# A change to a kernel

A Trainium2 kernel in raw Bass. Each change is traced through the code before it is run; then its result is given, and at the end why.

## The inputs

From the reference program:

~~~python
D_MODEL = 2048
BATCH = 1
SEQ = 256
DEPTH = 1
CHUNK = 64
Q_BLOCK = 128
MIX_WIDTH = D_MODEL
ATTN_WIDTH = MIX_WIDTH // 2
RET_WIDTH = MIX_WIDTH - ATTN_WIDTH
ATTN_HEADS = 8
HEAD_DIM = ATTN_WIDTH // ATTN_HEADS
KV_HEADS = 2
KV_WIDTH = KV_HEADS * HEAD_DIM
IDX_HEADS = 16
IDX_DIM = 64
TOPK_MAX = 256
RET_HEADS = 8
RET_DK = RET_WIDTH // RET_HEADS
RET_DV = RET_WIDTH // RET_HEADS
ROT_BASE = 10000.0
N_GROUPS = 4
EXPERTS_PER_GROUP = 8
N_EXPERTS = N_GROUPS * EXPERTS_PER_GROUP
TOP_EXPERTS = 2
EXPERT_FF = D_MODEL // 4
EPS = 1e-6
IN_SPLITS = (ATTN_WIDTH, KV_WIDTH, KV_WIDTH,
             IDX_HEADS * IDX_DIM, IDX_DIM, IDX_HEADS,
             RET_WIDTH, RET_WIDTH, RET_WIDTH, RET_WIDTH)
IN_WIDTH = sum(IN_SPLITS)
kernel_name = "hybrid_dsa_retention_hmoe"
_drawn_inputs = setup_inputs
def setup_inputs(seed: int = 0) -> dict:
    key = jax.random.key(seed)
    ks = jax.random.split(key, 16)
    f32 = jnp.float32
    def nrm(k, shape, fan_in):
        return jax.random.normal(k, shape, f32) * (fan_in ** -0.5)
    def gain(k, shape):
        return 1.0 + 0.01 * jax.random.normal(k, shape, f32)
    return {
        "x": jax.random.normal(ks[0], (BATCH, SEQ, D_MODEL), f32),
        "norm1_g": gain(ks[1], (DEPTH, D_MODEL)),
        "w_in": nrm(ks[2], (DEPTH, D_MODEL, IN_WIDTH), D_MODEL),
        "q_norm_g": gain(ks[3], (DEPTH, HEAD_DIM)),
        "k_norm_g": gain(ks[4], (DEPTH, HEAD_DIM)),
        "idx_k_ln_w": gain(ks[5], (DEPTH, IDX_DIM)),
        "idx_k_ln_b": 0.01 * jax.random.normal(ks[6], (DEPTH, IDX_DIM), f32),
        "ret_norm_g": gain(ks[7], (DEPTH, RET_WIDTH)),
        "w_out": nrm(ks[8], (DEPTH, MIX_WIDTH, D_MODEL), MIX_WIDTH),
        "norm2_g": gain(ks[9], (DEPTH, D_MODEL)),
        "w_group": nrm(ks[10], (DEPTH, D_MODEL, N_GROUPS), D_MODEL),
        "w_router": nrm(ks[11], (DEPTH, N_GROUPS, D_MODEL, EXPERTS_PER_GROUP), D_MODEL),
        "w1": nrm(ks[12], (DEPTH, N_EXPERTS, D_MODEL, EXPERT_FF), D_MODEL),
        "w3": nrm(ks[13], (DEPTH, N_EXPERTS, D_MODEL, EXPERT_FF), D_MODEL),
        "w2": nrm(ks[14], (DEPTH, N_EXPERTS, EXPERT_FF, D_MODEL), EXPERT_FF),
    }
def setup_inputs(seed=0):
    import zlib
    import numpy as np
    out = dict(_drawn_inputs(seed))
    spreads = {}
    factors = {'q_norm_g': 5.297,
     'k_norm_g': 6.074,
     'idx_k_ln_b': 4.309,
     'ret_norm_g': 4.447,
     'norm2_g': 3.047}
    for name, (base, spread) in spreads.items():
        noise = np.random.default_rng([zlib.crc32(name.encode()), seed]).standard_normal(out[name].shape)
        drawn = base * np.exp(spread * noise) if base else spread * noise
        out[name] = __import__('jax').numpy.asarray(drawn.astype(out[name].dtype))
    for name, factor in factors.items():
        out[name] = (out[name] * factor).astype(out[name].dtype)
    return out
~~~

## The kernel

This version passes the check below. Parts that the changes do not touch are left out, as marked.

~~~python
import math
from contextlib import ExitStack
import numpy as np
import concourse.bass as bass
from concourse import mybir
F32 = mybir.dt.float32
F32R = mybir.dt.float32r
I32 = mybir.dt.int32
U32 = mybir.dt.uint32
ALU = mybir.AluOpType
ACT = mybir.ActivationFunctionType
AX = mybir.AxisListType.X
P = 128
SEQ, D = 256, 2048
TH = SEQ // P
C = D // P
# ... lines 17 to 26 left out
NB = 512
# ... lines 28 to 31 left out
TEAM = P // SLOTS
PAIRS = TEAM // 2
WIDE = FF // 2
TEAMS = EXPERTS // TEAM
# ... lines 36 to 40 left out
OUT_ORDER = ([(nb, e) for half in range(2) for nb in range(2) for e in range(4 * half, 4 * half + 4)]
             + [(nb, e) for nb in range(2, OUT_BLOCKS) for e in range(BLOCK_UNITS)])
UNITS = UNITS_IN + len(OUT_ORDER)
FLAT_FREE = 65
OUT_DONE = [UNITS_IN + OUT_ORDER.index((nb, BLOCK_UNITS - 1)) + 1 for nb in range(OUT_BLOCKS)]
RAW = 4
SPLIT = 4
NARROW = UNITS - 8
X_PARTS = TH
RING, EXTRA = 8, 4
UP_CHUNKS, DOWN_CHUNKS = 4 * TEAM, 2 * TEAM
TEAM_CHUNKS = UP_CHUNKS + DOWN_CHUNKS
LAST_GROUP = TEAM_CHUNKS - TEAM
LAST_PIECES = [(0, 2, 0, 2), (0, 1, 2, 2), (1, 1, 2, 2)]
STORES = [(0, 2), (2, 1), (3, 1)]
IDENT, BEFORE, ONES, COS, SIN, REL, IOTA = 0, 128, 256, 384, 512, 640, 896
GID = IOTA + SEQ + 8
CONSTS = GID + EXPERTS
SSQ, RSTD, QKS, QKR, MU, VAR, M8, NEG, SUM, RCP, RETS, RETR, EPS_AT, SSQ2, RSTD2, SLOT_RSTD = (
# ... lines 60 to 70 stand in the diff
    return 3 if slot % 2 == 0 else 1
def first_landed(k):
    earlier = (*range(RING), *range(RING + EXTRA, k + 1))
    return 16 * sum(first_parts(i) for i in earlier if (first_slot(i) if i < RING else i % RING) == chunk_slot(k))
def chunk_landed(k):
    slot = chunk_slot(k)
    before = k // RING if slot % 2 == 0 else 0
    return 16 * (FIRST_FILLS[slot] - fills(slot) + before + 1)
def build(nc, x, norm1_g, w_in, q_norm_g, k_norm_g, idx_k_ln_w, idx_k_ln_b, ret_norm_g, w_out,
          norm2_g, w_group, w_router, w1, w3, w2, consts, out):
    ctx = ExitStack()
    with ctx:
        def sb(name, shape, dt=F32):
            return ctx.enter_context(nc.sbuf_tensor(name, shape, dt))
        def sem(name):
            return ctx.enter_context(nc.semaphore(name))
        base = (nc.sbuf_base + 31) // 32 * 32
        ring = sb("ring", [P, RING, 4096])
# ... lines 89 to 115 left out
        g2_col = sb("g2_col", [P, C])
        g2_gate = sb("g2_gate", [P, C])
        place = sb("place", [P, 4096])
        ps = ctx.enter_context(nc.psum_tensor("ps", [P, 8, 512], F32))
        proj = flat[:, :].rearrange("p (t n) -> p t n", t=TH)
        ident = const[:, IDENT:IDENT + P]
        before = const[:, BEFORE:BEFORE + P]
# ... lines 123 to 128 left out
        extra = [xs_flat, spare[0], spare[1], place[:, :]]
# ... lines 130 to 180 left out
        h_e = side_buf[:, 4096:6144].rearrange("p (c s) -> p c s", c=C)
        y_sb = side_buf[:, 0:2048]
        pick_p = const[:, COS:COS + 256].rearrange("p (t e s) -> p t e s", t=TH, e=TEAM)
# ... lines 184 to 186 left out
        hm = side_buf[:, 2816:3328]
        hm_T = side_buf[:, 3328:3840].rearrange("p (j s) -> p j s", j=J)
        def hm_lhsT(m, j):
            at = SLOTS * (2 * (m % 2) + j // 2)
            return hm_T[:, 2 * (m // 2) + j % 2, at:at + SLOTS]
        out_t = out.rearrange("b (t p) d -> p (b t) d", p=P)
        x_t = x.rearrange("b (t p) d -> p (b t) d", p=P)
        w_in_v = w_in.rearrange("l (c p) n -> p (l c) n", p=P)
        w_out_v = w_out.rearrange("l (c p) n -> p (l c) n", p=P)
        w1_v = w1.rearrange("l e (p c) f -> (l e) p (c f)", c=C)
        w3_v = w3.rearrange("l e (p c) f -> (l e) p (c f)", c=C)
        w2_v = w2.rearrange("l e (h p s) n -> (l e) h p (s n)", h=2, s=2)
        z_done = sem("z_done")
        extra_landed = [sem(f"extra_landed{i}") for i in range(EXTRA)]
        landed = [sem(f"landed{i}") for i in range(RING)]
        x_in = [sem(f"x_in{i}") for i in range(X_PARTS)]
        ident_in, const_in, g1_in, gains_in = sem("ident_in"), sem("const_in"), sem("g1_in"), sem("gains_in")
# ... lines 204 to 210 stand in the diff
        unit_used = sem("unit_used")
        z_turned = sem("z_turned")
        zT_hi_done, zT_lo_done = sem("zT_hi_done"), sem("zT_lo_done")
        zT_by_act, zT_by_dve = sem("zT_by_act"), sem("zT_by_dve")
        warmed, ssq_done, root_done, rstd_ready = sem("warmed"), sem("ssq_done"), sem("root_done"), sem("rstd_ready")
        evacuated = sem("evacuated")
        qk_ssq, qk_root, qk_done = sem("qk_ssq"), sem("qk_root"), sem("qk_done")
        qk_squared, qk_scaled = sem("qk_squared"), sem("qk_scaled")
        ik_var, ik_root = sem("ik_var"), sem("ik_root")
        eps_set = sem("eps_set")
        index_ready, rotated = sem("index_ready"), sem("rotated")
        bank_full, act_freed, dve_freed = sem("bank_full"), sem("act_freed"), sem("dve_freed")
        relu_read = sem("relu_read")
        scored, exp_done, prob_ready = sem("scored"), sem("exp_done"), sem("prob_ready")
        decay_ready, inner_ready = sem("decay_ready"), sem("inner_ready")
        ret_ssq, ret_root, ret_ready = sem("ret_ssq"), sem("ret_root"), sem("ret_ready")
        x2_done, first_half_done = sem("x2_done"), sem("first_half_done")
# ... lines 228 to 234 left out
        pick_ready, gather_done, h_e_ready = sem("pick_ready"), sem("gather_done"), sem("h_e_ready")
# ... lines 236 to 242 left out
        units = [(th, pair) for th in range(TH) for pair in range(HEADS // 2)]
        def s(*us):
            return [("s", u, "dve") for u in us]
        def a(kind, *what):
            return [(kind, w, "act") for w in what]
        uses = a("gr", 0) + a("ik", 0) + a("iq", 0, 1, 2, 3)
        uses += a("dots", *[(0, jj, par) for jj in range(2) for par in range(2)])
        uses += a("dots", *[(1, jj, par) for jj in range(4) for par in range(2)])
        uses += a("ak", 0) + a("aq", 0, 1, 2, 3) + s(0, 1) + a("pt", 0, 1) + s(2, 3)
        uses += a("o", 0, 1) + a("pt", 2, 3) + a("o", 2, 3) + s(4, 5) + a("pt", 4, 5) + s(6, 7)
        uses += a("o", 4, 5) + a("pt", 6, 7) + a("o", 6, 7)
        uses += a("rq", 0, 1, 2, 3) + a("rk", 0, 1, 2, 3)
        uses += [("rs", hh, "inner") for hh in range(HEADS)] + a("ro", 0, 1, 2, 3)
        uses += [("rt", k, "dve") for k in range(4)]
        number = {(kind, what): n for n, (kind, what, _) in enumerate(uses)}
        rt_turned = number[("rt", 3)] + 1
        def freed(n):
            who = uses[n][2]
            signal = {"act": act_freed, "dve": dve_freed, "inner": inner_ready}[who]
# ... lines 262 to 267 stand in the diff
            return IN_BLOCKS[pos]
        def unit(u):
            if u >= UNITS_IN:
                nb, e = OUT_ORDER[u - UNITS_IN]
                return BLOCKS + nb, (2 * e, 2 * e + 1), NB
            pos, e = u // BLOCK_UNITS, u % BLOCK_UNITS
            return pos, (2 * e, 2 * e + 1), block_cols(pos)[1]
        def split_slot(u):
            return u % SPLIT if u < NARROW else u % 2
        def split(part, u):
            at = part[split_slot(u) // 2] + split_slot(u) % 2 * 1024
            return w_split[:, at:at + 2 * unit(u)[2]]
        def raw(u):
            n = 2 * unit(u)[2]
            at = u // 2 % RAW * 2048 + u % 2 * n
            return raw_buf[:, at:at + n]
        def width(th):
# ... lines 285 to 287 left out
        def _(sp):
            def load_x(th):
                sp.dma_start(xs[:, th, :], x_t[:, th, :]).then_inc(x_in[th], 16)
            sp.dma_start(ident, consts[:, IDENT:IDENT + P]).then_inc(ident_in, 16)
            load_x(0)
            load_x(1)
            def load(k, number, dst=None, signal=None):
                if k < UP_CHUNKS:
                    pair, up, half, m = k // 8, k // 4 % 2, k // 2 % 2, k % 2
                    expert = bass.ds(number * TEAM + 2 * pair + m, 1)
                    src = (w3_v if up else w1_v)[expert, :, half * 4096:(half + 1) * 4096]
                else:
                    half, m = (k - UP_CHUNKS) // TEAM, k % TEAM
                    src = w2_v[bass.ds(number * TEAM + m, 1), half]
                if dst is None:
                    dst, signal = ring[:, chunk_slot(k), :], landed[chunk_slot(k)]
                sp.dma_start(dst, src.rearrange("o p n -> (o p) n")).then_inc(signal, 16)
            def load_matrix(k, number):
                pair, up, m = k // 8, k // 4 % 2, k // 2 % 2
                src = (w3_v if up else w1_v)[bass.ds(number * TEAM + 2 * pair + m, 1)]
# ... lines 308 to 322 stand in the diff
                else:
                    load(k, 0, extra[k - RING][:, 0:4096], extra_landed[k - RING])
            for q in range(UNITS // 2):
                if q == 5:
                    for dst, src in ((gain_q, q_norm_g), (gain_k, k_norm_g), (ln_w, idx_k_ln_w), (ln_b, idx_k_ln_b)):
                        sp.dma_start(dst, src.partition_broadcast(P).rearrange("p l n -> p (l n)")).then_inc(gains_in, 16)
                    sp.dma_start(gr_rows[:, :], ret_norm_g.rearrange("l (h d) -> (l h) d", d=HD)).then_inc(ret_gain_in, 16)
                    sp.dma_start(const[:, P:CONSTS], consts[:, P:CONSTS]).then_inc(const_in, 16)
                if q == 40:
                    load_first(11)
                if q == 63:
                    sp.wait_ge(ret_ready, 2)
                    sp.dma_start(g2_col[:, :], norm2_g.rearrange("l (p c) -> p (l c)", c=C)).then_inc(g2_in, 16)
                    sp.dma_start(g2_gate[:, :].rearrange("p (q c) -> p q c", q=4),
                                 norm2_g.rearrange("l (q p c) -> p (l q) c", q=4, c=4)).then_inc(g2_in, 16)
                    sp.dma_start(stage_g.rearrange("p (q n) -> p q n", q=4),
                                 w_group.rearrange("l (q p c) g -> p (l q) (c g)", q=4, c=4)).then_inc(router_in, 16)
# ... lines 340 to 342 left out
                if q >= RAW:
                    sp.wait_ge(lo_done, 2 * (q - RAW) + 2)
                at = raw_buf[:, q % RAW * 2048:(q % RAW + 1) * 2048]
                if 2 * q >= UNITS_IN:
                    nb, e = OUT_ORDER[2 * q - UNITS_IN]
                    src, c, col, n = w_out_v, 2 * e, nb * NB, NB
                else:
                    col, n = block_cols(q // 4)
                    src, c = w_in_v, q % 4 * 4
                if q == 0:
                    sp.dma_start(at[:, 0:2 * n].rearrange("p (c n) -> p c n", c=2),
                                 src[:, c:c + 2, col:col + n]).then_inc(raw_first, 16)
                    sp.dma_start(at[:, 2 * n:4 * n].rearrange("p (c n) -> p c n", c=2),
                                 src[:, c + 2:c + 4, col:col + n]).then_inc(raw_landed[0], 16)
                else:
                    sp.dma_start(at[:, 0:4 * n].rearrange("p (c n) -> p c n", c=4),
                                 src[:, c:c + 4, col:col + n]).then_inc(raw_landed[q % RAW], 16)
# ... lines 360 to 366 stand in the diff
                    load_matrix(k, number)
            def team(it, number):
                matrices(it, number)
                for k in range(UP_CHUNKS, TEAM_CHUNKS):
                    sp.wait_ge(ring_used, it * TEAM_CHUNKS + (k - RING + 1))
                    load(k, number)
            def last_team(it):
                matrices(it, TEAMS - 1)
                for k in range(UP_CHUNKS, LAST_GROUP):
                    sp.wait_ge(ring_used, it * TEAM_CHUNKS + (k - RING + 1))
                    load(k, TEAMS - 1)
                for i, (j, rows, n, count) in enumerate(LAST_PIECES):
                    for m in range(TEAM):
                        k = LAST_GROUP + m
                        if i == 0:
                            sp.wait_ge(ring_used, it * TEAM_CHUNKS + (k - RING + 1))
                        src = w2_v[(TEAMS - 1) * TEAM + m, 1].rearrange("p (s n) -> p s n", s=2)
                        dst = ring[:, chunk_slot(k), :].rearrange("p (s n) -> p s n", s=2)
                        cols = slice(n * NB, (n + count) * NB)
                        sp.dma_start(dst[:, j:j + rows, cols], src[:, j:j + rows, cols]).then_inc(piece_in[i], 16)
                for n, count in STORES:
                    sp.wait_ge(added, it * 8 + (16 + TH * (n + count)))
                    cols = slice(n * NB, (n + count) * NB)
                    sp.dma_start(out_t[:, :, cols], xs[:, :, cols]).then_inc(stored, 16)
            def load_residual_place(cols):
                src = w1_v[2, :, 0:4096].rearrange("p (t n) -> p t n", t=TH)
                sp.dma_start(xs[:, :, cols], src[:, :, cols]).then_inc(extra_landed[0], 16)
            sp.wait_ge(z_done, OUT_BLOCKS)
            sp.wait_ge(z_turned, 8 + OUT_BLOCKS)
            sp.wait_ge(ssq_done, TH + OUT_BLOCKS)
            load_residual_place(slice(0, D // 2))
            sp.wait_ge(unit_used, NARROW)
            load_first(9)
# ... lines 400 to 434 stand in the diff
            with sp.Fori(1, TEAMS - 1) as it:
                team(it, it)
            sp.wait_ge(flag_ready, 1)
            over = sp.value_load(flag[0:1, 0:1], min_val=0, max_val=1)
            with sp.If(over > 0):
                team(TEAMS - 1, TEAMS - 1)
                with sp.Fori(1, PASSES - 1) as pass_:
                    with sp.Fori(0, TEAMS) as number:
                        team(pass_ * TEAMS + number, number)
                with sp.Fori(0, TEAMS - 1) as number:
                    team(number + (PASSES - 1) * TEAMS, number)
                last_team(PASSES * TEAMS - 1)
            with sp.Else():
                last_team(TEAMS - 1)
            sp.wait_ge(stored, 16 * len(STORES))
        @block.gpsimd
        def _(pool):
# ... lines 452 to 480 left out
            pool.wait_ge(ring_used, 3 * TEAM)
# ... lines 482 to 485 left out
        def _(act):
            def norm_root(dst, src, n, signal):
                nc.scalar.activation(dst, src, ACT.Sqrt, bias=st[:, EPS_AT:EPS_AT + 1], scale=1.0 / n).then_inc(signal, 1)
# ... lines 489 to 494 left out
            def round_z(k):
                act.wait_ge(z_turned, k + 1)
                for c in (2 * k, 2 * k + 1):
                    nc.scalar.activation(zhi(c), ps[:, k, c % 2 * 256:(c % 2 + 1) * 256],
                                         ACT.Copy, scale=g_col[:, c:c + 1]).then_inc(zT_hi_done, 1)
# ... lines 500 to 502 left out
            def round_unit(u):
# ... lines 504 to 509 left out
                elif u >= SPLIT:
                    act.wait_ge(unit_used, u - SPLIT + 1)
                nc.scalar.copy(split(W_HI, u), raw(u)).then_inc(hi_done, 1)
            def evacuate(pos):
                col, n = block_cols(pos)
                act.wait_ge(unit_used, BLOCK_UNITS * (pos + 1))
                for th in range(TH):
                    nc.scalar.activation(proj[:, th, col:col + n], ps[:, 2 * (pos % 2) + th, 0:n],
                                         ACT.Silu if col >= RG else ACT.Copy,
                                         scale=st[:, RSTD + th:RSTD + th + 1]).then_inc(evacuated, 1)
            def take(kind, what, dst, extra=None, func=None):
                act.wait_ge(bank_full, number[(kind, what)] + 1)
                if extra is not None:
                    act.wait_ge(*extra)
                src = bank(kind, what)
                src = src[:, 0:dst.shape[-1]] if len(dst.shape) == 2 else src
                if func is None:
                    nc.scalar.copy(dst, src).then_inc(act_freed, 1)
                else:
                    nc.scalar.activation(dst, src, func).then_inc(act_freed, 1)
# ... lines 530 to 555 left out
            def decays(*hs):
                for hh in hs:
                    if hh >= 4:
                        act.wait_ge(inner_ready, hh - 3)
                    nc.scalar.activation(decay[:, hh % 4, :], const[:, REL:REL + 256], ACT.Exp,
                                         scale=LOG_GAMMA[hh]).then_inc(decay_ready, 1)
            def square_x2(nb):
                for th in range(TH):
                    act.wait_ge(x2_done, 2 * nb + th + 1)
                    i = 2 * nb + th
                    if nb < OUT_BLOCKS - 2:
                        src, dst = xs[:, th, nb * NB:(nb + 1) * NB], half_buf[:, nb * 1024:nb * 1024 + NB]
                    else:
                        act.wait_ge(z_done, 2 * nb + th + 1)
                        src = z_block(th, nb)
                        dst = side_buf[:, 4096:4096 + NB].rearrange("p (c i) -> p c i", c=C)
                    nc.scalar.activation(dst, src, ACT.Square,
# ... lines 573 to 579 left out
            for u in range(UNITS):
# ... lines 581 to 674 left out
                if u == 120:
                    for k in range(4):
                        act.wait_ge(bank_full, number[("rt", k)] + 1)
                        for h in (2 * k, 2 * k + 1):
                            c = HEADS + h
                            nc.scalar.activation(zhi(c), bank("rt", k)[:, h % 2 * 256:(h % 2 + 1) * 256],
                                                 ACT.Copy, scale=gr_col[:, h:h + 1]).then_inc(rt_hi, 1)
                for nb in range(OUT_BLOCKS - 1):
                    if u == OUT_DONE[nb] + 4 and nb < OUT_BLOCKS - 2:
                        square_x2(nb)
                    if u == OUT_DONE[nb] + 6:
                        copy_zT(nb)
            act.wait_ge(logits_turned, 1)
            nc.scalar.copy(turned_logits, ps[:, 5, 128:128 + SEQ]).then_inc(turned_read, 1)
            copy_zT(OUT_BLOCKS - 1)
            act.wait_ge(unit_used, UNITS)
            square_x2(OUT_BLOCKS - 2)
            square_x2(OUT_BLOCKS - 1)
            nc.scalar.activation(st[:, RSTD:RSTD + 1], st[:, EPS_AT:EPS_AT + 1], ACT.Sqrt).then_inc(warmed, 1)
            act.wait_ge(rstd_ready, 2)
            norm_root(st[:, RSTD2:RSTD2 + TH], st[:, RSTD2:RSTD2 + TH], D, root_done)
            def gathered(g, js=range(4)):
                for j in js:
                    act.wait_ge(gather_done, g * 4 + (j + 1))
                    for cc in range(4):
                        c = 4 * j + cc
                        last = nc.scalar.activation(h_e[:, c, :], ps[:, 2 + j % 2, cc * P:(cc + 1) * P], ACT.Copy,
# ... lines 702 to 708 stand in the diff
                                     accum_out=small[:, th, 1:2]).then_inc(g_expd, 1)
            for th in range(TH):
                nc.scalar.activation(small[:, th, 3:4], top8[:, th, 1, 1:2], ACT.Exp, bias=small[:, th, 2:3],
                                     scale=st[:, RSTD2 + th:RSTD2 + th + 1]).then_inc(e_expd, 1)
            gathered(0, (2, 3))
            def slot_rstd(it):
                act.wait_ge(gather_done, it * 4 + 4)
                nc.scalar.copy(st[:, SLOT_RSTD:SLOT_RSTD + PAIRS], ps[:, 7, 0:PAIRS]).then_inc(slot_rstd_ready, 1)
            slot_rstd(0)
            def activate(it):
                act.wait_ge(slot_rstd_ready, it + 1)
                act.wait_ge(ring_used, it * TEAM_CHUNKS + UP_CHUNKS)
                for a in range(PAIRS):
                    cols = slice(a * WIDE, (a + 1) * WIDE)
                    nc.scalar.activation(e_sb[:, cols], ps[:, 0, cols], ACT.Silu,
                                         scale=st[:, SLOT_RSTD + a:SLOT_RSTD + a + 1]).then_inc(silu_done, 1)
            def turned(it, more=True):
                act.wait_ge(hm_turned, it + 1)
                if more:
                    slot_rstd(it + 1)
                nc.scalar.copy(hm_T.rearrange("p j s -> p (j s)"), ps[:, 2, :]).then_inc(hm_T_ready, 1)
                act.wait_ge(gate_turned, it + 2)
                nc.scalar.copy(gate_T, ps[:, 3, 0:2 * P]).then_inc(gate_T_ready, 1)
            def team(it):
                activate(it)
                gathered(it + 1)
                turned(it)
                act.wait_ge(ring_used, it * TEAM_CHUNKS + TEAM_CHUNKS)
# ... lines 737 to 755 left out
        def _(v):
# ... lines 757 to 998 left out
            def top(th, a, src):
                n = mark(V.max(top8[:, th, a, :], src))
                v.wait_ge(dve_order, n)
                seen[th] = mark(V.max_index(idx8[:, th, a, :], top8[:, th, a, :], src))
# ... lines 1003 to 1040 left out
            def slots(src, g):
                pass_, number = (g >> 3) & (PASSES - 1), g & (TEAMS - 1)
                it = iota1[:, bass.ds(pass_ * SLOTS, SLOTS)].unsqueeze(1).unsqueeze(1).broadcast_to([P, TH, TEAM, SLOTS])
                col = src[:, :, bass.ds(number * TEAM, TEAM)].unsqueeze(3).broadcast_to([P, TH, TEAM, SLOTS])
                return it, col
            def pick_tokens(g):
                it, col = slots(posm, g)
                V.tensor_tensor(pick_p, col, it, ALU.is_equal).then_inc(pick_ready, 1)
# ... lines 1049 to 1077 left out
            def team(it, more=True, scattering=True):
# ... lines 1079 to 1083 left out
                v.wait_ge(gather_done, it * 4 + 4)
# ... lines 1085 to 1122 left out
        def _(pe):
            mm = nc.tensor.matmul
            def turn_x(k, th):
                if k == 7 and th == 0:
                    pe.wait_ge(g_ready, 1)
                for cc in range(2):
                    c = 2 * k + cc
                    last = nc.tensor.transpose(ps[:, k, (2 * cc + th) * P:(2 * cc + th + 1) * P],
# ... lines 1131 to 1134 left out
            for n in (NB, NB, NB // 2):
                mm(ps[:, 6, 0:n], half_buf[:, 0:P], half_buf[:, 0:n], start=True, stop=True)
# ... lines 1137 to 1146 left out
            def project_first():
# ... lines 1148 to 1152 left out
                for c, th, t in part:
                    mm(ps[:, th, 0:n], zhi(c)[:, t], wh[c], start=(c == 0), stop=False)
                for c, th, t in part:
                    mm(ps[:, th, 0:n], zlo(c)[:, t], wh[c], start=False, stop=False)
                pe.wait_ge(lo_done, 1)
                for c, th, t in part:
                    last = mm(ps[:, th, 0:n], zhi(c)[:, t], wl[c], start=False, stop=False)
                last.then_inc(unit_used, 1)
            def project(u):
                pos, chunks, n = unit(u)
                if pos == 0:
                    pe.wait_ge(zT_lo_done, max(4, 2 * u + 2))
                elif u % BLOCK_UNITS == 0:
                    if 1 < pos < BLOCKS:
                        pe.wait_ge(evacuated, TH * (pos - 1))
                if u >= UNITS_IN:
                    nb = pos - BLOCKS
                    if chunks[0] == 0:
# ... lines 1171 to 1174 left out
                    if chunks[0] < HEADS:
                        pe.wait_ge(mix_lo, chunks[0] // 2 + 1)
                    else:
                        k = (chunks[0] - HEADS) // 2
                        pe.wait_ge(*freed(number[("rt", k)]))
                pe.wait_ge(lo_done, u + 1)
                order = [(c, th) for c in chunks for th in range(TH)]
                if u == UNITS - 1:
                    order = [(c, th) for th in range(TH) for c in chunks]
                for c, th in order:
                    i = c - chunks[0]
# ... lines 1186 to 1189 left out
                    mm(b, zhi(c)[:, t], wh, start=(c == 0), stop=False)
                    mm(b, zhi(c)[:, t], wl, start=False, stop=False)
                    last = mm(b, zlo(c)[:, t], wh, start=False, stop=(c == C - 1))
# ... lines 1193 to 1208 left out
            def dots(th, *jjs):
                w = width(th)
                per = NB // w
                for jj in jjs:
                    pe.wait_ge(*freed(number[("iq", (per * jj + per - 1) // 2)]))
                    banks = [fill("dots", (th, jj, par)) for par in range(2)]
                    for i in range(per):
                        for par in range(2):
                            rows = slice(ID * par, ID * par + ID)
                            last = mm(banks[par][:, i * w:(i + 1) * w], iqT[rows, per * jj + i, th * P:(th + 1) * P],
                                      ikT[rows, 0:w], start=True, stop=True)
                    last.then_inc(bank_full, 2)
            def scores(*us):
                for u in us:
# ... lines 1223 to 1225 left out
                    for k in range(2):
                        last = mm(b[:, k * 256:k * 256 + width(th)], aqT[:, 2 * pr + k, th * P:(th + 1) * P],
# ... lines 1228 to 1239 left out
            def attend(*us):
                for u in us:
# ... lines 1242 to 1244 left out
                    for k in range(2):
                        for sh in range(th + 1):
                            i = k * (th + 1) + sh
                            last = mm(b[:, k * P:(k + 1) * P], proj[:, sh, AV + (pr // 2) * HD:AV + (pr // 2 + 1) * HD],
                                      p_t[u % 2][:, i * P:(i + 1) * P], start=(sh == 0), stop=(sh == th))
                    last.then_inc(bank_full, 1)
            def ret_scores(*hs):
                for hh in hs:
                    b = fill("rs", hh)
                    mm(b[:, 0:256], rkT[:, hh, 0:P], rqT[:, hh, :], start=True, stop=True)
                    mm(b[:, 256:384], rkT[:, hh, P:2 * P], rqT[:, hh, P:2 * P], start=True, stop=True).then_inc(bank_full, 1)
            def retain(*ks):
                for k in ks:
                    b = fill("ro", k)
                    pe.wait_ge(inner_ready, 2 * k + 2)
                    for i in range(2):
                        s_h = inner[:, 2 * k + i, :]
                        rv = [proj[:, th, RV + (2 * k + i) * HD:RV + (2 * k + i + 1) * HD] for th in range(TH)]
                        mm(b[:, i * 256:i * 256 + P], s_h[:, 0:P], rv[0], start=True, stop=True)
                        mm(b[:, i * 256 + P:i * 256 + 2 * P], s_h[:, P:2 * P], rv[0], start=True, stop=False)
                        last = mm(b[:, i * 256 + P:i * 256 + 2 * P], s_h[:, 2 * P:3 * P], rv[1], start=False, stop=True)
                    last.then_inc(bank_full, 1)
            def turn_z2(nb):
                for th in range(TH):
# ... lines 1269 to 1271 left out
                    for cc in range(4):
                        rows = xs[:, th, nb * NB:(nb + 1) * NB].rearrange("p (q c) -> p c q", c=4)[:, cc, :]
                        last = nc.tensor.transpose(ps[:, 6 + th, cc * P:(cc + 1) * P], rows, ident)
# ... lines 1275 to 1281 left out
            def early_logits(nb):
# ... lines 1283 to 1285 left out
                for cc in range(4):
                    c, g = 4 * nb + cc, cc % 2
                    last = mm(ps[64 * g:64 * (g + 1), 5, 128:128 + SEQ], gates_wide(c), zT[:, nb % 2, cc, :],
# ... lines 1289 to 1291 left out
            def turn_logits():
                pe.wait_ge(turned_read, 1)
                for th in range(TH):
                    mm(ps[:, 4 + th, 0:GATES], turned_logits[:, th * P:(th + 1) * P], halves_sum[:, :], start=True, stop=False)
            def last_logits(nb):
                for th in range(TH):
                    pe.wait_ge(zT_copied, 2 * nb + th + 1)
                    for cc in range(4):
                        last = mm(ps[:, 4 + th, 0:GATES], zT[:, nb % 2, cc, th * P:(th + 1) * P], gates(4 * nb + cc),
                                  start=False, stop=(cc == 3))
# ... lines 1302 to 1368 left out
                    pe.wait_ge(*freed(number[("rk", 3)]))
                    ret_scores(0, 1, 2, 3)
                if u == 101:
                    ret_scores(4, 5, 6, 7)
                if u == 106:
                    retain(0, 1, 2, 3)
            def unused(n):
                mm(ps[:, 0, 0:n], ident, const[:, 0:n], start=True, stop=True)
            turn_logits()
            turn_z2(OUT_BLOCKS - 1)
            pe.wait_ge(x2_done, TH * (OUT_BLOCKS - 1))
            unused(256)
            last_logits(OUT_BLOCKS - 1)
            for _ in range(3):
                mm(ps[:, 0, :], ident, const[:, 0:NB], start=True, stop=True)
            pe.wait_ge(sel_ready, 1)
            mm(ps[:, 1, 0:2 * EXPERTS], before, sel.rearrange("p t e -> p (t e)"), start=True, stop=False)
            mm(ps[:, 1, EXPERTS:2 * EXPERTS], ones, sel[:, 0, :], start=False, stop=True).then_inc(ranks_done, 1)
            mm(ps[:, 6, 0:EXPERTS], ones, sel[:, 0, :], start=True, stop=False)
            mm(ps[:, 6, 0:EXPERTS], ones, sel[:, 1, :], start=False, stop=True).then_inc(totals_done, 1)
            def gather(g, j):
                if j == 3:
                    pe.wait_ge(rstd_ready, 3)
                    for m in range(TEAM):
                        for h in range(2):
                            part = slice(SLOTS * (2 * (m % 2) + h), SLOTS * (2 * (m % 2) + h + 1))
                            for th in range(TH):
                                mm(ps[part, 7, m // 2:m // 2 + 1], pick_p[:, th, m, :], st[:, RSTD2 + th:RSTD2 + th + 1],
                                   start=(th == 0), stop=(th == TH - 1))
                for c in range(4 * j, 4 * j + 4):
                    for th in range(TH):
# ... lines 1400 to 1405 stand in the diff
                for s in range(8):
                    if s >= 2:
                        pe.wait_ge(added, it * 8 + (8 + s - 1))
                    th, n = s // 4, s % 4
                    mm(ps[:, 3 - s % 2, :], gate_T[:, th * P:(th + 1) * P], y_sb[:, n * NB:(n + 1) * NB],
                       start=True, stop=True).then_inc(scattered, 1)
            def landed_first(k):
                if k < RING:
                    pe.wait_ge(landed[first_slot(k)], 16 * first_parts(k))
                    return ring[:, first_slot(k), :]
                if k < RING + EXTRA:
                    pe.wait_ge(extra_landed[k - RING], 16 * {RING: 3, RING + 2: 2}.get(k, 1))
                    return extra[k - RING][:, 0:4096]
                pe.wait_ge(landed[chunk_slot(k)], first_landed(k))
                return ring[:, chunk_slot(k), :]
# ... lines 1421 to 1436 stand in the diff
                        for h in range(2):
                            part = slice(SLOTS * (2 * m + h), SLOTS * (2 * m + h + 1))
# ... lines 1439 to 1448 stand in the diff
                for up_ in range(2):
                    for half in range(2):
                        up(it, 0, up_, half)
                scatter(it)
                for up_ in range(2):
                    for half in range(2):
                        up(it, 1, up_, half)
            def turn_hm(it):
                pe.wait_ge(hm_ready, it + 1)
                for j in range(J):
                    last = nc.tensor.transpose(ps[:, 2, j * P:(j + 1) * P], hm[:, j * P:(j + 1) * P], ident)
                last.then_inc(hm_turned, 1)
            def turn_gate(it):
                pe.wait_ge(gate_ready, it + 1)
                for th in range(TH):
                    last = nc.tensor.transpose(ps[:, 3, th * P:(th + 1) * P],
                                               gate_p[:, th].rearrange("p e s -> p (e s)"), ident)
                last.then_inc(gate_turned, 1)
            def down(it, halves):
                for half in halves:
                    ks = [UP_CHUNKS + TEAM * half + m for m in range(TEAM)]
                    w = [landed_now(it, k) for k in ks]
                    for j in (2 * half, 2 * half + 1):
                        for n in range(4):
                            for m in range(TEAM):
                                part = slice(SLOTS * m, SLOTS * (m + 1))
                                last = mm(ps[part, 4 + n, :], hm_lhsT(m, j),
                                          w[m][:, j % 2 * D + n * NB:j % 2 * D + (n + 1) * NB],
                                          start=(j == 0), stop=(j == J - 1))
                    last.then_inc(ring_used, TEAM)
# ... lines 1479 to 1494 stand in the diff
                pe.wait_ge(added, it * 8 + 24)
            def between(it):
                pe.wait_ge(pick_ready, it + 2)
                for j in range(4):
                    pe.wait_ge(h_e_ready, it * 4 + (j + 3))
                    gather(it + 1, j)
                pe.wait_ge(h_e_ready, it * 4 + 7)
                turn_hm(it)
                pe.wait_ge(h_e_ready, it * 4 + 8)
                turn_gate(it)
                pe.wait_ge(hm_T_ready, it + 1)
                down(it, range(2))
            def last_down(it):
                turn_hm(it)
                turn_gate(it)
                pe.wait_ge(hm_T_ready, it + 1)
                down(it, (0,))
                pe.wait_ge(gate_T_ready, it + 2)
                def piece(i):
                    j0, rows, n0, count = LAST_PIECES[i]
                    pe.wait_ge(piece_in[i], 16 * TEAM)
                    for n in range(n0, n0 + count):
                        for j in range(j0, j0 + rows):
                            for m in range(TEAM):
                                part = slice(SLOTS * m, SLOTS * (m + 1))
                                at = j * D + n * NB
                                last = mm(ps[part, 4 + n, :], hm_lhsT(m, 2 + j),
                                          ring[:, chunk_slot(LAST_GROUP + m), at:at + NB], start=False, stop=(j == 1))
                        if j0 + rows == 2:
                            last.then_inc(y_whole, 1)
                def scatter_block(n):
                    pe.wait_ge(y_ready, it * 4 + (4 + n + 1))
                    for th in range(TH):
# ... lines 1528 to 1530 left out
                        mm(ps[:, 3 - s % 2, :], gate_T[:, th * P:(th + 1) * P], y_sb[:, n * NB:(n + 1) * NB],
# ... lines 1532 to 1558 left out
    for th in range(TH):
# ... lines 1560 to 1580 left out
~~~

## The check

Each version is built for the chip and then run in the instruction-level simulator with its race detector on. The run must end, and the outputs must be finite and agree with the reference within bounds. A version can fail by a data race, a semaphore race, a deadlock, NaN or inf, wrong values, a read of memory that it has not written, or a refusal by the build. The simulator fills memory that was never written with NaN and refuses most reads of bytes that still belong to an earlier tile.

## Change 1, to the kernel above

~~~diff
--- before.py
+++ after.py
@@ -60,11 +60,11 @@
     0, 2, 4, 24, 44, 48, 52, 68, 84, 100, 116, 132, 148, 150, 158, 160)
 LOG_GAMMA = [math.log1p(-2.0 ** (-5 - h)) for h in range(HEADS)]
 def first_slot(k):
-    return (k + EXTRA) % RING
+    return (4, 5, 0, 1, 6, 7, 2, 3)[k]
 def chunk_slot(k):
     return k % RING
 def first_parts(k):
-    return 2 if k < 4 or k in (RING + EXTRA, RING + EXTRA + 1) else 1
+    return {0: 2, 1: 2, 4: 2, 5: 2, RING + EXTRA: 3, RING + EXTRA + 1: 3}.get(k, 1)
 FIRST_FILLS = [sum(first_parts(k) for k in (*range(RING), *range(RING + EXTRA, TEAM_CHUNKS))
                    if (first_slot(k) if k < RING else k % RING) == slot) for slot in range(RING)]
 def fills(slot):
@@ -204,7 +204,8 @@
         g_turned, g_ready = sem("g_turned"), sem("g_ready")
         ret_gain_in, g2_in, router_in = sem("ret_gain_in"), sem("g2_in"), sem("router_in")
         stored = sem("stored")
-        ring_used, first_half_used = sem("ring_used"), sem("first_half_used")
+        ring_used, first_part_used = sem("ring_used"), sem("first_part_used")
+        first_gathered, first_evacuated = sem("first_gathered"), sem("first_evacuated")
         raw_first, ones_set = sem("raw_first"), sem("ones_set")
         raw_landed = [sem(f"raw_landed{i}") for i in range(RAW)]
         hi_done, lo_done = sem("hi_done"), sem("lo_done")
@@ -262,6 +263,8 @@
             return signal, sum(1 for w in uses[:n + 1] if w[2] == who)
         def bank(kind, what):
             return ps[:, 4 + number[(kind, what)] % 4, :]
+        def first_bank(c):
+            return (2, 3, 7)[c % 3]
         def zT_part(nb, th):
             return zT[:, nb % 2, :, th * P:(th + 1) * P]
         def block_cols(pos):
@@ -308,15 +311,15 @@
                 slot = chunk_slot(k)
                 sp.dma_start(ring[:, slot:slot + 2, :].rearrange("p a n -> p (a n)"),
                              src.rearrange("o p n -> (o p) n")).then_inc(landed[slot], 16)
-            def load_half(k, i, dst, signal):
+            def load_part(k, a, b, dst, signal):
                 pair, up, half, m = k // 8, k // 4 % 2, k // 2 % 2, k % 2
-                src = (w3_v if up else w1_v)[2 * pair + m, :, half * 4096 + i * 2048:half * 4096 + (i + 1) * 2048]
-                sp.dma_start(dst[:, i * 2048:(i + 1) * 2048], src).then_inc(signal, 16)
+                src = (w3_v if up else w1_v)[2 * pair + m, :, half * 4096 + a:half * 4096 + b]
+                sp.dma_start(dst[:, a:b], src).then_inc(signal, 16)
             def load_first_half(k, i):
                 if k < RING:
-                    load_half(k, i, ring[:, first_slot(k), :], landed[first_slot(k)])
+                    load_part(k, i * 2048, (i + 1) * 2048, ring[:, first_slot(k), :], landed[first_slot(k)])
                 else:
-                    load_half(k, i, extra[k - RING], extra_landed[k - RING])
+                    load_part(k, i * 2048, (i + 1) * 2048, extra[k - RING], extra_landed[k - RING])
             def load_first(k):
                 if k < RING:
                     load(k, 0, ring[:, first_slot(k), :], landed[first_slot(k)])
@@ -360,7 +363,7 @@
                 if q == FLAT_FREE:
                     sp.wait_ge(bank_full, rt_turned)
                 if FLAT_FREE <= q < FLAT_FREE + 4:
-                    load_first((q - FLAT_FREE - EXTRA) % RING)
+                    load_first((2, 3, 6, 7)[q - FLAT_FREE])
             def matrices(it, number):
                 for k in range(0, UP_CHUNKS, 2):
                     sp.wait_ge(ring_used, it * TEAM_CHUNKS + (k + 1 - RING + 1))
@@ -400,35 +403,35 @@
             sp.wait_ge(lo_done, UNITS - 6)
             load_first_half(0, 0)
             sp.wait_ge(unit_used, UNITS - 6)
-            load_first_half(2, 0)
+            load_first_half(4, 0)
             sp.wait_ge(lo_done, UNITS - 4)
             load_first_half(0, 1)
             sp.wait_ge(unit_used, UNITS - 4)
-            load_first_half(2, 1)
+            load_first_half(4, 1)
             sp.wait_ge(z_done, 2 * 3)
             sp.wait_ge(z_turned, 8 + 2 * 3)
             load_residual_place(slice(D // 2, 3 * NB))
             sp.wait_ge(lo_done, UNITS - 2)
             load_first_half(1, 0)
             sp.wait_ge(unit_used, UNITS - 2)
-            load_first_half(3, 0)
+            load_first_half(5, 0)
             sp.wait_ge(lo_done, UNITS)
             load_first_half(1, 1)
             sp.wait_ge(unit_used, UNITS)
-            load_first_half(3, 1)
+            load_first_half(5, 1)
             load_first_half(10, 0)
             sp.wait_ge(z_turned, 8 + 2 * OUT_BLOCKS)
             sp.wait_ge(z_done, 2 * OUT_BLOCKS)
             load_residual_place(slice(3 * NB, D))
             sp.wait_ge(logits_done, TH)
             load_first_half(10, 1)
-            for i in range(2):
-                if i == 0:
-                    sp.wait_ge(first_half_used, 1)
+            for a, b in ((0, 1024), (1024, 2048), (2048, 4096)):
+                if b <= 2048:
+                    sp.wait_ge(first_part_used, b // 1024)
                 else:
                     sp.wait_ge(ring_used, 2)
                 for k in (RING + EXTRA, RING + EXTRA + 1):
-                    load_half(k, i, ring[:, chunk_slot(k), :], landed[chunk_slot(k)])
+                    load_part(k, a, b, ring[:, chunk_slot(k), :], landed[chunk_slot(k)])
             for k in range(RING + EXTRA + 2, TEAM_CHUNKS):
                 sp.wait_ge(ring_used, k - RING + 1 if k >= 2 * RING + EXTRA else k - RING - EXTRA + 1)
                 load(k, 0)
@@ -702,7 +705,13 @@
                                                     scale=g2_col[:, c:c + 1])
                     last.then_inc(h_e_ready, 1)
             act.wait_ge(g2_in, 32)
-            gathered(0, (0, 1))
+            for c in range(8):
+                if c % 4 < 3:
+                    act.wait_ge(first_gathered, 3 * (c // 4) + c % 4 + 1)
+                else:
+                    act.wait_ge(gather_done, c // 4 + 1)
+                nc.scalar.activation(h_e[:, c, :], ps[:, first_bank(c), 0:P], ACT.Copy,
+                                     scale=g2_col[:, c:c + 1]).then_inc(first_evacuated if c % 4 < 3 else h_e_ready, 1)
             act.wait_ge(bias_ready, TH)
             for th in range(TH):
                 nc.scalar.activation(g_exp[:, th, :], g_in[:, th, :], ACT.Exp, bias=small[:, th, 0:1],
@@ -1400,6 +1409,19 @@
                         last = mm(ps[:, 2 + j % 2, (c % 4) * P:(c % 4 + 1) * P], z[:, th, c * P:(c + 1) * P],
                                   pick_p[:, th].rearrange("p e s -> p (e s)"), start=(th == 0), stop=(th == TH - 1))
                 last.then_inc(gather_done, 1)
+            def evacuated_first(c):
+                if c % 4 < 3:
+                    pe.wait_ge(first_evacuated, 3 * (c // 4) + c % 4 + 1)
+                else:
+                    pe.wait_ge(h_e_ready, c // 4 + 1)
+            def gather_chunks(cs):
+                for c in cs:
+                    if c >= 3:
+                        evacuated_first(c - 3)
+                    for th in range(TH):
+                        last = mm(ps[:, first_bank(c), 0:P], z[:, th, c * P:(c + 1) * P],
+                                  pick_p[:, th].rearrange("p e s -> p (e s)"), start=(th == 0), stop=(th == TH - 1))
+                    last.then_inc(first_gathered if c % 4 < 3 else gather_done, 1)
             def scatter(it):
                 pe.wait_ge(y_ready, it * 4 + 4)
                 pe.wait_ge(gate_T_ready, it + 1)
@@ -1421,16 +1443,18 @@
             def landed_now(it, k):
                 pe.wait_ge(landed[chunk_slot(k)], it * (16 * fills(chunk_slot(k))) + chunk_landed(k))
                 return ring[:, chunk_slot(k), :]
-            def up(it, pair, up, half, here=None):
+            def up(it, pair, up, half, here=None, chunks=range(8)):
                 if here:
                     w = [here(8 * pair + 4 * up + 2 * half + m) for m in range(2)]
                 elif half == 0:
                     w = [landed_now(it, 8 * pair + 4 * up + 2 * m) for m in range(2)]
                 else:
                     w = [ring[:, chunk_slot(8 * pair + 4 * up + 2 * m + 1), :] for m in range(2)]
-                for cc in range(8):
+                for cc in chunks:
                     c = 8 * half + cc
-                    if pair == up == 0 and cc % 4 == 0:
+                    if here and pair == up == half == 0:
+                        evacuated_first(c)
+                    elif pair == up == 0 and cc % 4 == 0:
                         pe.wait_ge(h_e_ready, it * 4 + (c // 4 + 1))
                     for m in range(2):
                         slots = slice(SLOTS * (2 * pair + m), SLOTS * (2 * pair + m + 1))
@@ -1439,10 +1463,12 @@
                             last = mm(ps[part, up, pair * WIDE:(pair + 1) * WIDE], h_e[:, c, slots],
                                       w[m][:, cc * NB + h * WIDE:cc * NB + (h + 1) * WIDE],
                                       start=(c == 0), stop=(c == C - 1))
-                    if here and pair == up == half == 0 and cc == 3:
-                        last.then_inc(first_half_used, 1)
-                if here:
+                    if here and pair == up == half == 0 and cc in (1, 3):
+                        last.then_inc(first_part_used, 1)
+                if here and chunks[-1] == 7:
                     last.then_inc(ring_used, 2)
+                elif here:
+                    pass
                 elif half == 1:
                     last.then_inc(ring_used, 4)
             def ups(it):
@@ -1479,16 +1505,19 @@
             def first_team():
                 pe.wait_ge(pick_ready, 1)
                 pe.wait_ge(z_done, TH * OUT_BLOCKS)
-                for j in range(2):
-                    gather(0, j)
-                up(0, 0, 0, 0, landed_first)
+                gather_chunks(range(4))
+                up(0, 0, 0, 0, landed_first, range(4))
+                gather_chunks(range(4, 8))
+                up(0, 0, 0, 0, landed_first, range(4, 8))
+                up(0, 0, 1, 0, landed_first)
                 for j in (2, 3):
-                    pe.wait_ge(h_e_ready, j - 1)
+                    pe.wait_ge(h_e_ready, 2)
                     gather(0, j)
                 up(0, 0, 0, 1, landed_first)
-                for pair, up_ in ((0, 1), (1, 0), (1, 1)):
+                up(0, 0, 1, 1, landed_first)
+                for up_ in range(2):
                     for half in range(2):
-                        up(0, pair, up_, half, landed_first)
+                        up(0, 1, up_, half, landed_first)
             def turn_over(it):
                 between(it)
                 ups(it + 1)
~~~

### Trace

1. The diff, hunk by hunk.
- `first_slot` becomes (4,5,0,1,6,7,2,3); `first_parts` is 2 for k=0,1,4,5 and 3 for k=12,13; `FIRST_FILLS` follows.
- `first_part_used` replaces `first_half_used`; `first_gathered` and `first_evacuated` are new.
- `first_bank(c)`: PSUM banks 2, 3, 7.
- `load_part(k,a,b)` replaces `load_half`.
- q=65..68 load k=2,3,6,7.
- Late half loads use k=4,5 instead of 2,3; k=12,13 load in three parts.
- ACT: `gathered(0,(0,1))` becomes eight single-chunk copies.
- PE: `evacuated_first`, `gather_chunks`, `up(..., chunks)`, and a reordered `first_team`.

2. Slots of the early loads. Old: slots 0..3 at q=65..68, then k=0,1,2,3 into slots 4,5,6,7 in halves. New: k=2,3,6,7 go to slots 0,1,2,3; k=0,1 to 4,5; k=4,5 to 6,7. Each slot is filled at the same point, behind the same waits, with the same byte range. Only the source differs. For k=4: pair 0, up 1, half 0, m 0, so w3 expert 0 columns 0:4096, which `up(0,0,1,0)` reads through `here(4)`, `here(5)`. Source and reader agree.

3. `landed` counts.
- First waits: k=0,1,4,5 wait for 32 (two DMAs), k=2,3,6,7 for 16 (one).
- Slot 4: k=0 (2), k=12 (3), k=20 (1), `FIRST_FILLS`=6. `first_landed(12)`=16·(2+3)=80, and five DMAs are issued. Slot 5 is the same with k=1,13,21.
- Slot 6: k=4 (2), 14, 22, total 4; `first_landed(14)`=48.
- Slot 0: k=2, k=16, total 2; `first_landed(16)`=32.
- `landed_now(1,0)` = 16·3 + 16·(2−3+0+1) = 48, the first fill after the two. It matches.

4. Can a part of k=12 fill the count of k=0? The PE waits for `landed[4]`≥32 in the first `up` call. Part (0,1024) is issued after `first_part_used`≥1, raised at cc=1 behind that wait. The second call, `range(4, 8)`, waits again for 32 while counts up to 64 arrive, unordered with that wait. The value was already met and observed by the same engine, so only the first two DMAs satisfy it. A repeated, already met wait is a small residual risk with the detector.

5. Overwrite of slots 4,5 by parts. With NB=512, cc reads columns cc·512:(cc+1)·512. Part 0:1024 needs cc=0,1 read: `first_part_used`=1 is raised on the last matmul of cc=1. Part 1024:2048 needs cc=2,3: value 2 comes at cc=3. Part 2048:4096 waits `ring_used`≥2. The first call has `chunks[-1]`=3 and takes `elif here: pass`. The second ends at 7 and increments by 2. The Trainium skill page "TensorE: Matmul & The Clock Gate" states that matmuls start and end in program order, so the increment on the last covers the earlier ones.

6. `ring_used` against the new order of use. After each step: k0,1 (slots 4,5) gives 2; k4,5 (6,7) gives 4; k2,3 (0,1) gives 6; k6,7 (2,3) gives 8; extras 8,9 give 10; 10,11 give 12; 12,13 give 14; 14,15 give 16. The SP waits `k-11` for k<20:
- k=14 (slot 6) waits 3, k=15 (slot 7) waits 4; both are met at 4, after k4,5.
- k=16,17 (slots 0,1) wait 5,6; met at 6, after k2,3.
- k=18,19 (slots 2,3) wait 7,8; met at 8.
- k=20,21 wait 13,14; k=22,23 wait 15,16.
Every refill follows its slot's reader, and the total of 16 is unchanged.

7. Gather and evacuation counts. `first_bank` for c=0..7 is 2,3,7,2,3,7,2,3. The PE raises `first_gathered` 1,2,3 (c=0,1,2), `gather_done` 1 (c=3), `first_gathered` 4,5,6 (c=4,5,6), `gather_done` 2 (c=7). The ACT waits the same values, and raises `first_evacuated` 1..3, `h_e_ready` 1, `first_evacuated` 4..6, `h_e_ready` 2. Chunk c≥3 waits `evacuated_first(c-3)`, the earlier user of its bank: c=3 needs 1, c=6 needs `h_e_ready` 1, c=7 needs `first_evacuated` 4. `up` waits `evacuated_first(c)` before reading `h_e[:, c]`. Each PE wait names a copy whose gather came earlier in PE order, so no cycle forms. `gather_done` and `h_e_ready` still stand at 2 before j=2, so later counts hold.

8. Do `h_e_ready` 1 and 2 still mean "four chunks done"? They ride on the copies of c=3 and c=7. The PE also waits for each other copy by `first_evacuated`: 1..3 in the first `up` call, 4..6 in the second. All eight chunks are thus covered by their own signals.

9. Banks 2,3 at `gather(0,2)` and `gather(0,3)`. The last readers are c=6 (bank 2) and c=7 (bank 3). `first_evacuated` 6 was awaited in `up`, and `h_e_ready`≥2 is awaited before both gathers. Bank 7 is written by j=3 (`mm(ps[part, 7, ...])`). Its last copy, c=5, was awaited as `first_evacuated` 5. `slot_rstd(0)` waits `gather_done`≥4. Closed.

10. The new early write of bank 7, `gather_chunks` c=2. The earlier writer is `turn_z2(3)`, into `ps[:, 6+th]`, read by `copy_zT(3)`, whose body is left out. In the printed PE code, `last_logits(3)` waits `zT_copied`≥2·3+1+1=8 for th=1, and that precedes `first_team` in PE order. If th=1's copy is the ACT's read of bank 7, the wait closes the hazard. Whether the DVE also reads bank 7 there (`z_turned`, `z_done`) is in lines left out. `first_team` begins with `z_done`≥8 and `pick_ready`≥1, the latter raised by a late DVE instruction. The old j=3 write to bank 7 came after one further wait, `rstd_ready`≥3, which the new write lacks. No printed line shows a bank 7 reader that depends on it.

11. Accumulation bits. The Trainium skill page "PSUM — Partial Sum Buffer" says a first matmul clears the written-bits of its whole bank on the quadrants it writes, and warns about two open groups. Gathers now land between the two halves of the bank 0 group, but they write banks 2, 3, 7 only. `up(0,0,1,0)` opens bank 1 while bank 0's group is open, which is a different bank. Pair 1 starts only after both pair 0 groups stop. In each gather, th=0 starts and th=1 stops before the next chunk reuses the bank. Each copy reads `0:P`, exactly what was written.

12. Bank 1 is now written earlier. It holds the ranks (`ranks_done`), read by the DVE in lines left out. `posm`, which `pick_tokens` reads, appears to be derived from them, and `pick_ready`≥1 is awaited first. `up(0,0,1,0)` has pair≠up, so it waits nothing on `h_e`; chunks 0..7 were awaited in step 8. `up(0,0,0,1)` waits `h_e_ready` 3 and 4 at c=8 and 12.

13. Neighbours on ACT. The copies precede `bias_ready` and the Exp calls, then `gathered(0,(2,3))`. The PE waits added between them depend only on the eight copies, on `landed[4,5]`≥32 and on `landed[6,7]`≥32, loaded before any `first_part_used` wait. The copy's operands have the same form as in `gathered`: fp32 PSUM in, pointer scale.

14. Weighing. Slot order, DMA counts, bank rotation and accumulation groups all agree in the printed lines, and no certain fault appears. The riskiest new access is the c=2 gather into bank 7, closed by `pe.wait_ge(zT_copied, 2 * nb + th + 1)`. A possible semaphore complaint on the repeated `landed` wait ranks second. The version is expected to pass.

Verdict before the run: it passes the check (chance of passing: 80 in 100).

### Result

The version passed the check.

## Why change 1 passed

A near version failed with a data race:

~~~text
PsumBankConflict: PSUM bank conflict (core 0): Activation READ(ps) and the earlier PE WRITE(ps) both use PSUM bank 2, partitions 0-31, and nothing orders them: the earlier instruction is PE instruction #2057 and engine Activation is only synchronized with PE instructions through #2051.
Prior Instruction I-5284 :  PE Matmult out=[dt.float32@ps_set+1408:[[4096, 128], [1, 128]]] in=[dt.float32@const_set+512:[[1192, 128], [1, 128]], dt.float32@buf_a_set+2432:[[4096, 128], [1, 128]]] start_tensor_calc=False stop_tensor_calc=True tile_size=(128, 128) tile_position=(0, 0)  update:S[gather_done]++1
[cut]
~~~

From that version to this one (the hunks that bear on the fault; 4 others are left out):

~~~diff
--- before.py
+++ after.py
@@ -264,4 +264,6 @@
         def bank(kind, what):
             return ps[:, 4 + number[(kind, what)] % 4, :]
+        def first_bank(c):
+            return (2, 3, 7)[c % 3]
         def zT_part(nb, th):
             return zT[:, nb % 2, :, th * P:(th + 1) * P]
@@ -703,16 +705,12 @@
                                                     scale=g2_col[:, c:c + 1])
                     last.then_inc(h_e_ready, 1)
-            def first_evacuations(js):
-                for j in js:
-                    for cc in range(4):
-                        c = 4 * j + cc
-                        if cc < 3:
-                            act.wait_ge(first_gathered, 3 * j + cc + 1)
-                        else:
-                            act.wait_ge(gather_done, j + 1)
-                        nc.scalar.activation(h_e[:, c, :], ps[:, 2 + j % 2, cc * P:(cc + 1) * P], ACT.Copy,
-                                             scale=g2_col[:, c:c + 1]).then_inc(first_evacuated if cc < 3 else h_e_ready, 1)
             act.wait_ge(g2_in, 32)
-            first_evacuations((0, 1))
+            for c in range(8):
+                if c % 4 < 3:
+                    act.wait_ge(first_gathered, 3 * (c // 4) + c % 4 + 1)
+                else:
+                    act.wait_ge(gather_done, c // 4 + 1)
+                nc.scalar.activation(h_e[:, c, :], ps[:, first_bank(c), 0:P], ACT.Copy,
+                                     scale=g2_col[:, c:c + 1]).then_inc(first_evacuated if c % 4 < 3 else h_e_ready, 1)
             act.wait_ge(bias_ready, TH)
             for th in range(TH):
@@ -1411,7 +1409,18 @@
                         last = mm(ps[:, 2 + j % 2, (c % 4) * P:(c % 4 + 1) * P], z[:, th, c * P:(c + 1) * P],
                                   pick_p[:, th].rearrange("p e s -> p (e s)"), start=(th == 0), stop=(th == TH - 1))
-                    if first and c % 4 < 3:
-                        last.then_inc(first_gathered, 1)
                 last.then_inc(gather_done, 1)
+            def evacuated_first(c):
+                if c % 4 < 3:
+                    pe.wait_ge(first_evacuated, 3 * (c // 4) + c % 4 + 1)
+                else:
+                    pe.wait_ge(h_e_ready, c // 4 + 1)
+            def gather_chunks(cs):
+                for c in cs:
+                    if c >= 3:
+                        evacuated_first(c - 3)
+                    for th in range(TH):
+                        last = mm(ps[:, first_bank(c), 0:P], z[:, th, c * P:(c + 1) * P],
+                                  pick_p[:, th].rearrange("p e s -> p (e s)"), start=(th == 0), stop=(th == TH - 1))
+                    last.then_inc(first_gathered if c % 4 < 3 else gather_done, 1)
             def scatter(it):
                 pe.wait_ge(y_ready, it * 4 + 4)
@@ -1499,12 +1506,12 @@
                 pe.wait_ge(pick_ready, 1)
                 pe.wait_ge(z_done, TH * OUT_BLOCKS)
-                gather(0, 0, True)
+                gather_chunks(range(4))
                 up(0, 0, 0, 0, landed_first, range(4))
-                gather(0, 1, True)
+                gather_chunks(range(4, 8))
                 up(0, 0, 0, 0, landed_first, range(4, 8))
                 up(0, 0, 1, 0, landed_first)
                 for j in (2, 3):
-                    pe.wait_ge(h_e_ready, j - 1)
-                    gather(0, j, True)
+                    pe.wait_ge(h_e_ready, 2)
+                    gather(0, j)
                 up(0, 0, 0, 1, landed_first)
                 up(0, 0, 1, 1, landed_first)
~~~

The delicate place is the overlap of ScalarE copies with PE gathers at the start of `first_team`. The rule comes from the Trainium skill page "PSUM — Partial Sum Buffer": two engines on one bank and quadrant collide even at different columns, so the guard must be per bank and quadrant, not per column.

The near version packed chunks 0..3 into one bank, `ps[:, 2 + j % 2, ...]`, and released the copies of chunks 0..2 on `first_gathered`, each as soon as its own chunk was written. The message names the write at `ps_set+1408` = 2·512 + 384: bank 2, chunk 3, the closing matmul that raises `gather_done`. Activation was synchronized through #2051, six before #2057, so the reader is likely chunk 0's copy.

Here `first_bank(c)` rotates over `(2, 3, 7)`. While chunk c is copied, chunks c+1 and c+2 go to other banks, and chunk c+3 is held by `evacuated_first(c - 3)`. Each copy waits on the increment of its own chunk's last matmul.

The packed write still stands in `gather` for j=2,3. There `gathered` waits on `gather_done`, raised after all four chunks, and `first_evacuated` 6 and `h_e_ready` 2 free banks 2 and 3 beforehand.

On a chip that page predicts a collision error and wrong reads for the near version (not run).

The trace in hindsight. The forecast was right. Step 7 decided it: banks 2,3,7,2,3,7,2,3 with `evacuated_first(c-3)` close the conflict the near version hit, though step 14 ranked bank 7 as riskiest. Step 10 is false in "one further wait, `rstd_ready`≥3": the old j=3 write also followed `h_e_ready`≥2 and the `landed` waits of `up(0, 0, 0, 0, landed_first)`. The counts in steps 3, 6, 7 and 9 recount correctly. Step 10 rested on the left-out `copy_zT` body and DVE lines, step 12 on a guess that `posm` derives from the ranks. The pass settles both, and step 4's repeated `landed` wait, for the simulator only.

To carry over. When PSUM evacuation is signalled per chunk instead of per bank, check that every matmul able to run beside a copy writes a different bank (or quadrant), and that the next write to the copied bank waits on that copy. Disjoint columns of one bank give no protection.
